# Two-layer stack of FFNs, token mixing, gated embeddings and RMS norms

A Trainium2 kernel in Tile, and a series of changes to it. Each change is traced through the code, then its result is given.

The activations stay in eight SBUF tiles `x` of 128 by 544, and weights are streamed through 85 shared slots, each split into a float32r high and low part so that three matmuls stand for one fp32 product. Every FFN begins with a few plain groups of ordinary products while background steps build normalised operands in `sets`; the remaining groups use seven products per pair of output blocks. Each weight unit of four blocks, or each product, calls `tick`, which runs the deferred steps in `later` and a share of the background list. Four two-bank PSUM tiles `ps` are handed out in rotation by `bank` and `ring_bank`. Accesses to a tile are tracked in the order in which the code emits them and get their waits from that order, so the result rests on which step is emitted first.

## The inputs

The reference program's inputs, by name, type and shape:

~~~text
x_prompt: float32 [1, 512, 1024]
x_sample: float32 [8, 4, 1024]
state_conv: float32 [2, 8, 2, 512]
state_pool: float32 [2, 8, 15, 512]
p_prompt: float32 [2, 1, 512, 256]
p_sample: float32 [2, 8, 4, 256]
g_ffn1: float32 [2, 1024]
w_ffn1_up: float32 [2, 1024, 5632]
w_ffn1_down: float32 [2, 2816, 1024]
g_mix: float32 [2, 1024]
w_in: float32 [2, 1024, 6144]
a_ln_g: float32 [2, 512]
a_ln_b: float32 [2, 512]
a_ws: float32 [2, 4, 128, 128]
a_bs: float32 [2, 4, 128]
a_out: float32 [2, 512, 1024]
b_conv: float32 [2, 3, 512]
b_out: float32 [2, 512, 1024]
c_w: float32 [2, 4, 128, 128]
c_scale: float32 [2, 512]
c_out: float32 [2, 512, 1024]
w_o: float32 [2, 1024, 1024]
g_ffn2: float32 [2, 1024]
w_ffn2_up: float32 [2, 1024, 5632]
w_ffn2_down: float32 [2, 2816, 1024]
g_ple: float32 [2, 1024]
w_ple_gate: float32 [2, 1024, 1024]
w_ple_proj: float32 [2, 256, 1024]
g_final: float32 [1024]
~~~

## The kernel

This version passes the check below.

~~~python
from collections import deque
import numpy as np
import concourse.bass as bass
import concourse.tile as tile
from concourse import mybir
F32 = mybir.dt.float32
F32R = mybir.dt.float32r
AF = mybir.ActivationFunctionType
ALU = mybir.AluOpType
PSUM = bass.MemoryType.PSUM
P = 128
L = 2
D = 1024
KD = D // P
SEQ = 512
NS = 8
TS = 4
T = SEQ + NS * TS
HT = T // 2
DFF = 2816
NFF = DFF // P
FF_PARTS = (4, 6, 6, 6)
NPLE = 2
G = 4
EPS = 1e-6
WINS = (2, 4, 8, 16)
LB = 15
CB = 2
PCOLS = LB + SEQ
QCOLS = NS * (LB + TS)
CCOLS = CB + SEQ
UC = 512
UT = UC // P
NSLOT = 85
LOADS = 5
USE_MERGE = 51
AHEAD = 5
MAX_AHEAD = 24
EXTRA = 0, 2, 0, 2, 0, 2, 2
N_PLAIN = 5, 4
FF_BG = 4
RMS_AT = 6, 13
RMS_AT0 = 7, 1
TOK0 = T - P
GN_FFN1, GN_MIX, GN_FFN2, GN_PLE = range(4)
PB_GF = L * 4 * KD
PB_CS = PB_GF + KD
PB_CW = PB_CS + L * G
PB_IC = PB_CW + L * 3 * G
PB_N = PB_IC + LB
SI_C = G * NS * CB
SI_N = SI_C + G * NS * LB
SO_CP = 0
SO_CS = SO_CP + G * CB
SO_CN = SO_CS + G * NS * CB
SO_PP = 0
SO_PS = SO_PP + G * LB
SO_PN = SO_PS + G * NS * LB
Z_U, Z_V, Z_B, Z_C, Z_XB, Z_XC, Z_G = 0, 4, 8, 12, 16, 20, 24
PRODUCTS = (("W21", "B11"), ("R3", "T2"), ("W22", "B21"), ("R1", "T1"), ("R2", "T3"), ("R4", "B22"), ("W12", "T4"))
N_WEIGHTS = L * (2 * (D * 2 * DFF + DFF * D) + D * 48 * P + 3 * SEQ * D + G * P * P + 2 * D * D + NPLE * P * D)
def _places(seq):
    places = []
    off = 0
    for i, (kind, spec) in enumerate(seq):
        if kind == "P" or spec[0] == 0:
            u0 = i
            at, off = off, off + P * UC * (1 if kind == "P" else 4)
        places.append((at, u0))
    assert off == N_WEIGHTS
    return places
class Null:
    def __getattr__(self, name):
        return self
    def __call__(self, *a, **k):
        return self
    def __getitem__(self, i):
        return self
NULL = Null()
class Kern:
    def __init__(self, nc, ins, outs, sb, pp, plan=None):
        self.nc, self.ins, self.outs = nc, ins, outs
        self.sb = sb
        self.dry = plan is None
        self.seq, self.use = ([], [0]) if self.dry else plan
        self.used = 0
        self.held = ()
        self.extra = 0
        self.names = 0
        self.free = deque(range(NSLOT))
        self.owner = {}
        self.x = [self.mk([P, T], f"x{i}") for i in range(KD)]
        self.ps = [pp.tile([P, 2, 512], F32, tag=f"ps{i}", name=f"ps{i}") for i in range(4)]
        self.psi = 0
        self.rstd = self.mk([P, T], "rstd")
        self.acc = self.mk([P, T], "acc")
        self.cols = self.mk([P, 40], "cols")
        self.ident = self.mk([P, P], "ident")
        self.ones = self.mk([P, P], "ones")
        self.par = self.mk([P, PB_N], "par")
        self.wst = self.mk([P, G, P], "wst")
        self.wsd = self.mk([P, G, NS * TS], "wsd")
        self.mv = self.mk([P, 5, 8], "mv")
        self.cst = self.mk([P, NS * (CB + TS)], "cst")
        self.cso = self.mk([P, SO_CN], "cso")
        self.u = -1
        self.cur = None
        self.left = 0
        self.n_st = [0, 0, 0, 0]
        self.raw = {}
        self.ops = {}
        self.start = True
        self.later = []
        self.bg = deque()
        self.bg_ticks = 1
        self.bg_credit = 0
        if not self.dry:
            self.places = _places(self.seq)
    def mk(self, shape, name, dt=F32):
        return self.sb.tile(shape, dt, tag=name, name=name)
    def slot(self, dt=F32, shape=(P, T)):
        self.used += 1
        if self.dry:
            self.use[-1] = max(self.use[-1], self.used)
            return NULL, 0
        return self.alloc(dt, shape)
    def alloc(self, dt, shape=(P, T)):
        i = self.free.popleft()
        self.names += 1
        return self.sb.tile(list(shape), dt, tag=f"s{i}", name=f"s{i}_{self.names}"), i
    def drop(self, *slots):
        self.used -= len(slots)
        if not self.dry:
            self.release(slots)
    def release(self, slots):
        self.free.extend(s[1] for s in slots)
    def bank(self, n=2):
        t = [self.ps[(self.psi + i) % 4] for i in range(n)]
        self.psi += n
        return t
    def tick(self):
        due = [f for n, f in self.later if n <= 1]
        self.later = [(n - 1, f) for n, f in self.later if n > 1]
        for f in due:
            f()
        self.bg_credit += len(self.bg) / self.bg_ticks
        self.bg_ticks = max(1, self.bg_ticks - 1)
        while self.bg and self.bg_credit > 0:
            self.bg_credit -= 1
            self.bg.popleft()()
    def background(self, fs, ticks):
        self.bg.extend(fs)
        self.bg_ticks = ticks
        self.bg_credit = 0
    def flush(self):
        while self.bg or self.later:
            while self.bg:
                self.bg.popleft()()
            self.tick()
    def weight(self, u):
        kind, spec = self.seq[u]
        return (PRODUCTS[spec[0]][0] if kind == "S" else ""), *self.places[u]
    def new_raw(self, w, u0, readers):
        t = self.alloc(F32)
        self.raw[w, u0] = [t, readers]
        return t[0][:, :UC]
    def read_raw(self, w, u0):
        return self.raw[w, u0][0][0][:, :UC]
    def done_raw(self, w, u0):
        r = self.raw[w, u0]
        r[1] -= 1
        if r[1] == 0:
            self.release((r[0],))
            del self.raw[w, u0]
    def load(self, u):
        w, at, u0 = self.weight(u)
        dma = self.nc.sync.dma_start
        def src(i=0, n=1):
            return self.ins["wts"][at:at + P * UC * n].rearrange("(p c) -> p c", c=UC * n)[:, i * UC:(i + 1) * UC]
        if w == "":
            dma(out=self.new_raw(w, u0, 1), in_=src())
        elif w in ("W12", "W21", "W22"):
            t = self.new_raw(w, u0, 1 if w == "W12" else 2)
            dma(out=t, in_=src(("W11", "W12", "W21", "W22").index(w), 4))
        if w in ("R3", "R2"):
            w = "R1" if w == "R3" else w
            t = self.new_raw(w, u0, 2 if w == "R1" else 1)
            dma(out=t, in_=src(0, 4))
            self.nc.gpsimd.dma_start(out=t, in_=src(1 if w == "R1" else 2, 4), accum_op=ALU.add)
    def split_add(self, u):
        w, _, u0 = self.weight(u)
        if w in ("R3", "R4"):
            a, b = ("R1", "W21") if w == "R3" else ("R3", "W22")
            self.nc.vector.tensor_add(self.new_raw(w, u0, 2 if w == "R3" else 1), self.read_raw(a, u0), self.read_raw(b, u0))
            self.done_raw(a, u0)
            self.done_raw(b, u0)
    def split_hi(self, u):
        w, _, u0 = self.weight(u)
        self.ops[u] = a, b = self.alloc(F32R), self.alloc(F32R)
        self.nc.scalar.activation(a[0][:, :UC], self.read_raw(w, u0), AF.Copy)
    def split_lo(self, u):
        w, _, u0 = self.weight(u)
        hi, lo = (t[0][:, :UC] for t in self.ops[u])
        self.nc.vector.tensor_sub(lo, self.read_raw(w, u0), hi.bitcast(F32))
        self.done_raw(w, u0)
    def stage(self, i):
        u = self.n_st[i]
        if i and self.n_st[i - 1] <= u:
            self.stage(i - 1)
        (self.load, self.split_add, self.split_hi, self.split_lo)[i](u)
        self.n_st[i] += 1
    def unit(self, entry):
        self.u += 1
        if self.dry:
            self.seq.append(entry)
            self.use.append(self.used)
            return NULL, NULL
        self.release(self.held)
        to = self.u + AHEAD
        for v in range(self.n_st[3], self.n_st[3] + self.extra):
            if to < v <= self.u + MAX_AHEAD and self.fits(v + 1):
                to = v
        for i, d in ((3, 0), (2, 1), (1, 2), (0, 2 + LOADS)):
            while self.n_st[i] <= min(to + d, len(self.seq) - 1):
                self.stage(i)
        self.held = self.ops.pop(self.u)
        return tuple(t[0][:, :UC] for t in self.held)
    def fits(self, v):
        return all(self.use[t + 1] + 2 * (v - t + 1) + LOADS + 4 <= NSLOT for t in range(self.u, min(v + 1, len(self.seq))))
    def take(self, name, l, k, m, n=1):
        if self.left == 0:
            entry = ["P", []] if self.dry else self.seq[self.u + 1]
            self.cur = self.unit(entry)
            self.tick()
            self.left = UT
        assert n <= self.left
        o = UT - self.left
        self.left -= n
        if self.dry:
            self.seq[-1][1].extend((name, l, k, m + i) for i in range(n))
        hi, lo = self.cur
        return hi[:, o * P:(o + n) * P], lo[:, o * P:(o + n) * P]
    def mm3(self, ps, w, xs, first, last):
        wh, wl = w
        xh, xl = xs
        for i, (a, b) in enumerate(((wl, xh), (wh, xh), (wh, xl))):
            for h in range(2):
                bh = b[h] if isinstance(b, tuple) else b[:, h * HT:(h + 1) * HT]
                self.nc.tensor.matmul(ps[:, h, :HT], a, bh,
                                      start=first and i == 0, stop=last and i == 2)
    def gemm(self, outs, kouter=False, hooks=()):
        pst = self.bank(len(outs))
        hooks = dict(hooks)
        n = 0
        if kouter:
            order = [(k, i) for k in range(len(outs[0][3])) for i in range(len(outs))]
        else:
            order = [(k, i) for i, o in enumerate(outs) for k in range(len(o[3]))]
        for k, i in order:
            name, l, m, xs, k0 = outs[i]
            self.mm3(pst[i], self.take(name, l, k0 + k, m), xs[k], k == 0, k == len(xs) - 1)
            n += 1
            if n in hooks:
                hooks[n]()
        return pst
    def mm_s(self, ps, w, xs, q, first, last):
        wh, wl = (a[:, q * P:(q + 1) * P] for a in w)
        xh, xl = xs
        for i, (a, b) in enumerate(((wl, xh), (wh, xh), (wh, xl))):
            self.nc.tensor.matmul(ps, a, b, start=first and i == 0, stop=last and i == 2)
    def s_unit(self, i, name, l, m1, m2):
        assert self.left == 0
        return self.unit(("S", (i, name, l, m1, m2)))
    @staticmethod
    def pv(ps):
        return ps[:, :, :HT]
    @staticmethod
    def v2(ap):
        return ap.rearrange("p (h c) -> p h c", h=2)
    def split_to(self, src, hi, lo, scale=None):
        nc = self.nc
        if scale is None:
            nc.scalar.activation(hi, src, AF.Copy)
            nc.vector.tensor_sub(lo, src, hi.bitcast(F32))
        else:
            nc.scalar.activation(hi, src, AF.Copy, scale=scale)
            nc.vector.scalar_tensor_tensor(lo, src, scale, hi.bitcast(F32), op0=ALU.mult, op1=ALU.subtract)
    def rpair(self):
        return self.slot(F32R), self.slot(F32R)
    def split_new(self, src, scale=None):
        a, b = self.rpair()
        hi, lo = a[0][:, :], b[0][:, :]
        self.split_to(src, hi, lo, scale)
        return (hi, lo), (a, b)
    def gain(self, l, which, m):
        o = (l * 4 + which) * KD + m
        return self.par[:, o:o + 1]
    def sumsq(self, m):
        nc = self.nc
        if m == 0:
            nc.scalar.activation(self.acc[:, :], self.x[m][:, :], AF.Square)
        else:
            s = self.slot()
            nc.scalar.activation(s[0][:, :], self.x[m][:, :], AF.Square)
            nc.vector.tensor_add(self.acc[:, :], self.acc[:, :], s[0][:, :])
            self.drop(s)
    def next_in(self, nxt, ms, gain):
        if gain is not None:
            for i in ms:
                ap, sl = self.split_new(self.x[i][:, :], gain(i))
                nxt[0].append(ap)
                nxt[1].extend(sl)
        for i in ms:
            self.sumsq(i)
    def s_inputs(self, gain, full=False):
        nc = self.nc
        h1, h2 = slice(0, HT), slice(HT, T)
        sets, tiles, sl, zs = [], [], [], []
        def steps(q):
            st = {}
            sets.append({})
            def load():
                st["e"] = [self.slot() for _ in range(2)]
                for i in range(2):
                    m = 2 * q + i
                    nc.vector.scalar_tensor_tensor(st["e"][i][0][:, :], self.x[m][:, :], gain(m), self.rstd[:, :],
                                                   op0=ALU.mult, op1=ALU.mult)
            def own(hi, lo=None):
                sl.extend((hi, lo) if lo else (hi,))
                return hi[0], (lo or hi)[0]
            def hi_b():
                E1, E2 = (e[0] for e in st["e"])
                a, b = own(*self.rpair()), own(*self.rpair())
                if full:
                    st["b"] = [(E1[:, :], a[0][:, :], a[1][:, :])]
                    tiles.append((a[0][:, :], a[1][:, :]))
                else:
                    z = self.slot(F32R)
                    zs.append(z)
                    z = z[0]
                    st["b"] = [(E1[:, h1], a[0][:, h1], a[1][:, h1]), (E1[:, h2], z[:, h1], z[:, h2])]
                    tiles.append(((a[0][:, h1], z[:, h1]), (a[1][:, h1], z[:, h2])))
                st["b"].append((E2[:, :], b[0][:, :], b[1][:, :]))
                tiles.append((b[0][:, :], b[1][:, :]))
                for src, hi, lo in st["b"]:
                    nc.scalar.activation(hi, src, AF.Copy)
                st["a"] = a
                for n, t, h in (("B11", a, h1), ("B21", b, h1), ("B22", b, h2)):
                    sets[q][n] = (t[0][:, h], t[1][:, h])
            def lo_b():
                for src, hi, lo in st["b"]:
                    nc.vector.tensor_sub(lo, src, hi.bitcast(F32))
            def sums():
                A, E = (e[0] for e in st["e"])
                st["t"] = self.slot()
                B = st["t"][0]
                nc.vector.tensor_sub(A[:, h1], A[:, h1], A[:, h2])
                nc.vector.tensor_sub(B[:, h2], A[:, h2], E[:, h2])
                nc.vector.tensor_add(B[:, h1], E[:, h2], A[:, h1])
                nc.vector.tensor_sub(A[:, h2], E[:, h1], B[:, h1])
                self.drop(st["e"][1])
            def hi_t():
                A, B = st["e"][0][0], st["t"][0]
                c = own(*self.rpair())
                if full:
                    d = own(*self.rpair())
                    t1, t4 = ((d[0][:, h], d[1][:, h]) for h in (h1, h2))
                    st["h"] = ((A[:, :], d[0][:, :], d[1][:, :]), (B[:, :], c[0][:, :], c[1][:, :]))
                else:
                    a, d = st["a"], own(self.slot(F32R))
                    t1, t4 = (a[0][:, h2], a[1][:, h2]), (d[0][:, h1], d[1][:, h2])
                    st["h"] = ((A[:, h1], *t1), (B[:, :], c[0][:, :], c[1][:, :]), (A[:, h2], *t4))
                for src, hi, lo in st["h"]:
                    nc.scalar.activation(hi, src, AF.Copy)
                sets[q].update(T1=t1, T2=(c[0][:, h1], c[1][:, h1]), T3=(c[0][:, h2], c[1][:, h2]), T4=t4)
            def lo_t():
                for src, hi, lo in st["h"]:
                    nc.vector.tensor_sub(lo, src, hi.bitcast(F32))
                self.drop(st["e"][0], st["t"])
            return load, hi_b, lo_b, sums, hi_t, lo_t
        fs = [steps(q) for q in range(KD // 2)]
        n = len(fs)
        def order(lo, hi):
            return [fs[d - i + lo][i] for d in range(n + hi - lo) for i in range(lo, hi) if 0 <= d - i + lo < n]
        return sets, tiles, sl, zs, order(0, 3) + order(3, 6)
    def tok0(self, i):
        return i * P if i < 4 else TOK0
    def inv_sqrt(self, v, s, r, t):
        nc = self.nc
        nc.scalar.activation(s, v, AF.Sqrt)
        nc.vector.reciprocal(r, s)
        nc.vector.tensor_mul(t, r, r)
        nc.vector.tensor_mul(t, t, v)
        nc.vector.tensor_scalar(t, t, -0.5, 1.5, op0=ALU.mult, op1=ALU.add)
        nc.vector.tensor_mul(r, r, t)
    def rms_sum(self, ps):
        nc = self.nc
        for i in range(5):
            t0 = self.tok0(i)
            nc.tensor.matmul(ps[:, i:i + 1], self.acc[:, t0:t0 + P], self.ones[:, 0:1], start=True, stop=True)
        v = self.cols[:, 0:5]
        r = self.cols[:, 16:21]
        nc.vector.tensor_scalar(v, ps[:, 0:5], 1.0 / D, EPS, op0=ALU.mult, op1=ALU.add)
        self.inv_sqrt(v, self.cols[:, 8:13], r, self.cols[:, 24:29])
        self.diag = self.slot()
        dg = self.diag[0]
        for i in range(4):
            nc.vector.tensor_scalar_mul(dg[:, i * P:(i + 1) * P], self.ident[:, :], r[:, i:i + 1])
        nc.vector.tensor_scalar_mul(dg[:, SEQ:], self.ident[:, P - NS * TS:], r[:, 4:5])
    def rms_bc(self, ps, pd):
        nc = self.nc
        for i in range(4):
            nc.tensor.matmul(ps[:, i * P:(i + 1) * P], self.ones[:, :], self.diag[0][:, i * P:(i + 1) * P], start=True, stop=True)
        nc.tensor.matmul(pd, self.ones[:, :], self.diag[0][:, SEQ:], start=True, stop=True)
        nc.scalar.activation(self.rstd[:, :SEQ], ps, AF.Copy)
        nc.scalar.activation(self.rstd[:, SEQ:], pd, AF.Copy)
        self.drop(self.diag)
    def rms_hooks(self, then=None):
        st = {}
        start, self.start = self.start, False
        def first():
            st["ps"], = self.bank(1)
            self.rms_sum(st["ps"][:, 0, :])
            if start:
                self.later.append((RMS_AT0[1], second))
        def second():
            self.rms_bc(st["ps"][:, 0, :], st["ps"][:, 1, :NS * TS])
            if then:
                self.background(*then)
        if start:
            self.later.append((RMS_AT0[0], first))
            return ()
        return tuple(zip(RMS_AT, (first, second)))
    def scaled(self, ps):
        t = self.slot()
        self.nc.vector.tensor_mul(self.v2(t[0][:, :]), self.pv(ps), self.v2(self.rstd[:, :]))
        return t
    def ring_bank(self):
        n = self.psi
        self.psi += 1
        return self.ps[n % 4][:, n // 4 % 2, :]
    def s_pair(self, name, l, m1, m2, sets, s1, s2):
        nc = self.nc
        h1, h2 = slice(0, HT), slice(HT, T)
        q_ = self.slot()
        q1, V = q_[0][:, h1], q_[0][:, h2]
        a, b = s1[0], s2[0]
        for i, (w, x) in enumerate(PRODUCTS):
            bk = self.ring_bank()[:, :HT]
            wt = self.s_unit(i, name, l, m1, m2)
            for q, xs in enumerate(sets):
                self.mm_s(bk, wt, xs[x], q, q == 0, q == len(sets) - 1)
            if w == "W21":
                nc.scalar.activation(q1, bk, AF.Copy)
            elif w == "R3":
                nc.vector.tensor_sub(V, bk, q1)
            elif w == "W22":
                nc.vector.tensor_add(b[:, h1], bk, q1)
            elif w == "R1":
                b5 = bk
            elif w == "R2":
                nc.vector.tensor_add(a[:, h1], bk, V)
                nc.vector.tensor_sub(V, V, b5)
                nc.vector.tensor_sub(a[:, h2], a[:, h1], b5)
            elif w == "R4":
                nc.vector.tensor_sub(b[:, h2], bk, V)
            else:
                nc.vector.tensor_add(a[:, h1], a[:, h1], bk)
            self.tick()
        self.drop(q_)
    def ff_group(self, up, l, j, xg, plain, hs, hsl, then=None, scaled=True):
        nc = self.nc
        t_, o_ = self.slot(), self.slot()
        t, o = t_[0], o_[0]
        a, b = self.rpair()
        hi, lo = a[0][:, :], b[0][:, :]
        hs.append((hi, lo))
        hsl.extend((a, b))
        def dz():
            nc.scalar.activation(t[:, :], t[:, :], AF.Silu)
        def d1():
            nc.vector.tensor_mul(o[:, :], o[:, :], t[:, :])
        def d2():
            nc.scalar.activation(hi, o[:, :], AF.Copy)
        def d3():
            nc.vector.tensor_sub(lo, o[:, :], hi.bitcast(F32))
            self.drop(t_, o_)
        if plain:
            start = self.start
            pg, pu = self.gemm([(up, l, j, xg, 0), (up, l, NFF + j, xg, 0)], kouter=plain == 1,
                               hooks=self.rms_hooks(then=then) if plain == 1 else ())
            def e0():
                nc.vector.tensor_mul(self.v2(t[:, :]), self.pv(pg), self.v2(self.rstd[:, :]))
            def ez():
                nc.scalar.activation(self.v2(t[:, :]), self.pv(pg), AF.Silu)
            def e1():
                nc.vector.tensor_mul(self.v2(o[:, :]), self.pv(pu), self.v2(t[:, :]))
            def e2():
                nc.vector.tensor_mul(o[:, :], o[:, :], self.rstd[:, :])
            fin = (e0, dz, e1, e2, d2, d3) if not scaled else (ez, e1, d2, d3)
            if start:
                def s0():
                    nc.scalar.activation(self.v2(t[:, :]), self.pv(pg), AF.Copy)
                    nc.scalar.activation(self.v2(o[:, :]), self.pv(pu), AF.Copy)
                def s1():
                    nc.vector.tensor_mul(t[:, :], t[:, :], self.rstd[:, :])
                def s2():
                    nc.vector.tensor_mul(o[:, :], o[:, :], t[:, :])
                fin = (s0,) + (None,) * (sum(RMS_AT0) - 5) + (s1, dz, s2, e2, d2, d3)
        else:
            self.s_pair(up, l, NFF + j, j, xg, o_, t_)
            fin = (dz, d1, d2, d3)
        self.later += [(1 + i, f) for i, f in enumerate(fin) if f]
    def ffn(self, l, which, xin, gin, gain, tail=None):
        nc = self.nc
        xg, xs = xin
        up, dn = f"w_ffn{which}_up", f"w_ffn{which}_down"
        nxt = ([], [])
        sets, xr, sl, zs, steps = self.s_inputs(gin)
        plain = N_PLAIN[0 if self.start else 1]
        then = steps, UT * plain - FF_BG - (sum(RMS_AT0) - 4 if self.start else 0)
        def down(m, hs, hsl, j0, last=False):
            pst = self.gemm([(dn, l, m, hs, j0), (dn, l, m + 1, hs, j0)], kouter=last and m == 0)
            for i in range(2):
                xm = self.v2(self.x[m + i][:, :])
                nc.vector.scalar_tensor_tensor(xm, self.pv(pst[i]), 0.5, xm, op0=ALU.mult, op1=ALU.add)
            if last:
                self.next_in(nxt, (m, m + 1), gain)
                if m == 0 and tail:
                    tail()
            if m == KD - 2:
                self.drop(*hsl)
        todo = deque()
        j0 = 0
        self.extra = EXTRA[0]
        for n in FF_PARTS:
            hs, hsl = [], []
            items = len(todo)
            for i in range(n):
                j = j0 + i
                if j == plain:
                    self.flush()
                if xg is not xr and len(xr) == KD:
                    xg = xr
                    self.drop(*xs)
                if j == plain:
                    self.drop(*zs)
                if j < plain:
                    self.ff_group(up, l, j, xg, 1 + j, hs, hsl, then, xg is xr)
                else:
                    self.ff_group(up, l, j, sets, 0, hs, hsl)
                while j >= plain and len(todo) > items * (n - 1 - i) // n:
                    down(*todo.popleft())
            todo.extend((m, hs, hsl, j0) for m in range(0, KD, 2))
            j0 += n
        self.flush()
        self.drop(*sl)
        self.extra = EXTRA[1]
        while todo:
            down(*todo.popleft(), last=True)
        return nxt
    def layer_consts(self, l):
        nc = self.nc
        q = nc.gpsimd
        nc.sync.dma_start(out=self.wst[:, :, :], in_=self.ins["wst"][l])
        nc.sync.dma_start(out=self.wsd[:, :, :], in_=self.ins["wsd"][l])
        q.affine_select(self.wst[:, :, :], self.wst[:, :, :], pattern=[[0, G], [1, P]],
                        compare_op=ALU.is_ge, fill=0.0, base=0, channel_multiplier=-1)
        q.affine_select(self.wsd[:, :, :], self.wsd[:, :, :], pattern=[[0, G], [1, NS * TS]],
                        compare_op=ALU.is_ge, fill=0.0, base=P - NS * TS, channel_multiplier=-1)
        wsd4 = self.wsd[:, :, :].rearrange("p g (n t) -> p g n t", t=TS)
        q.affine_select(wsd4, wsd4, pattern=[[0, G], [-TS, NS], [0, TS]],
                        compare_op=ALU.is_ge, fill=0.0, base=-(P - NS * TS), channel_multiplier=1)
    @staticmethod
    def nt(ap, t):
        return ap.rearrange("p (n t) -> p n t", t=t)
    def to_seq(self, ps, buf, sbuf, lb, scale=True):
        nc = self.nc
        r = self.rstd
        n1 = SEQ - HT
        sv = self.nt(sbuf, lb + TS)
        parts = ((buf[:, lb:lb + HT], ps[:, 0, :HT], r[:, :HT]),
                 (buf[:, lb + HT:lb + SEQ], ps[:, 1, :n1], r[:, HT:SEQ]),
                 (sv[:, :, lb:], self.nt(ps[:, 1, n1:HT], TS), self.nt(r[:, SEQ:], TS)))
        for o, i, f in parts:
            if scale:
                nc.vector.tensor_mul(o, i, f)
            else:
                nc.scalar.activation(o, i, AF.Copy)
        return sv
    def mix(self, l, xin, gin, gain):
        nc = self.nc
        xg, xs = xin
        st_in = self.slot()
        nc.gpsimd.dma_start(out=st_in[0][:, :SI_N], in_=self.ins["st_in"][l])
        sets, xr, sl, _, steps = self.s_inputs(gin, True)
        def W(z):
            return ("w_in", l, z, xg, 0)
        def W2(z):
            return ("w_in", l, z, xr, 0)
        def pair(z1, z2):
            s1, s2 = self.slot(), self.slot()
            self.s_pair("w_in", l, z1, z2, sets, s1, s2)
            return s1, s2
        yb, yb_s, conv = [], [], {}
        def conv_in(j, c_, x_):
            c, x = c_[0], x_[0]
            sv = self.nt(self.cst[:, :], CB + TS)
            nc.vector.memset(x[:, :CB], 0.0)
            nc.vector.tensor_mul(x[:, CB:CCOLS], x[:, CB:CCOLS], c[:, :SEQ])
            nc.vector.tensor_mul(sv[:, :, CB:], sv[:, :, CB:], self.nt(c[:, SEQ:T], TS))
            o = j * NS * CB
            nc.scalar.activation(self.cso[:, SO_CP + j * CB:SO_CP + (j + 1) * CB], x[:, CCOLS - CB:CCOLS], AF.Copy)
            o = SO_CS + j * NS * CB
            nc.scalar.activation(self.nt(self.cso[:, o:o + NS * CB], CB), sv[:, :, TS:], AF.Copy)
            ys = self.nt(c[:, SEQ:T], TS)
            for k in range(3):
                o = PB_CW + (l * 3 + k) * G + j
                wk = self.par[:, o:o + 1]
                if k == 0:
                    nc.scalar.activation(c[:, :SEQ], x[:, 0:SEQ], AF.Copy, scale=wk)
                    nc.scalar.activation(ys, sv[:, :, 0:TS], AF.Copy, scale=wk)
                else:
                    nc.vector.scalar_tensor_tensor(c[:, :SEQ], x[:, k:k + SEQ], wk, c[:, :SEQ], op0=ALU.mult, op1=ALU.add)
                    nc.vector.scalar_tensor_tensor(ys, sv[:, :, k:k + TS], wk, ys, op0=ALU.mult, op1=ALU.add)
            self.drop(x_)
            conv[j] = c_
        def conv_x(j, ps):
            x_ = self.slot()
            sv = self.to_seq(ps, x_[0], self.cst[:, :], CB)
            o = j * NS * CB
            nc.scalar.activation(sv[:, :, :CB], self.nt(st_in[0][:, o:o + NS * CB], CB), AF.Copy)
            return x_
        def gate_b(j, ps):
            b_ = self.slot()
            b = b_[0]
            nc.vector.tensor_mul(self.v2(b[:, :]), self.pv(ps), self.v2(conv[j][0][:, :]))
            ap, sl = self.split_new(b[:, :])
            yb.append(ap)
            yb_s.extend(sl)
            self.drop(b_, conv.pop(j))
        self.extra = EXTRA[2]
        pc, px = self.gemm([W(Z_C), W(Z_XB)], kouter=True, hooks=self.rms_hooks(then=(steps, 24)))
        conv_in(0, self.scaled(pc), conv_x(0, px))
        for j in range(1, G):
            pc1, = self.gemm([W(Z_C + j)])
            c_ = self.scaled(pc1)
            px1, = self.gemm([W(Z_XB + j)])
            conv_in(j, c_, conv_x(j, px1))
        assert len(xr) == KD
        self.drop(*xs)
        def row(name):
            t = self.slot()
            nc.gpsimd.dma_start(out=t[0][:, :SEQ], in_=self.ins[name][l:l + 1, :].partition_broadcast(P))
            return t
        rows = [row("a_ln_g"), row("a_ln_b")]
        vslots = self.bank(3)
        vb = [vslots[i // 2][:, i % 2, :] for i in range(5)]
        self.extra = EXTRA[3]
        for k in range(KD):
            wh, wl = self.take("w_in", l, k, Z_V, 4)
            xh, xl = xr[k]
            for i in range(5):
                t0 = self.tok0(i)
                for q, (a, b) in enumerate(((xh, wl), (xh, wh), (xl, wh))):
                    nc.tensor.matmul(vb[i], a[:, t0:t0 + P], b, start=(k == 0 and q == 0), stop=(k == KD - 1 and q == 2))
        vs = [self.slot() for _ in range(5)]
        vt = [s[0] for s in vs]
        mv = self.mv
        def v_in(i):
            nc.scalar.activation(vt[i][:, :SEQ], vb[i], AF.Gelu_apprx_tanh)
            nc.vector.bn_stats(mv[:, i, 2:8], vt[i][:, :SEQ])
            nc.vector.bn_aggr(mv[:, i, 0:2], mv[:, i, 2:8])
        def v_stat():
            cv = mv[:, :, 2]
            nc.vector.tensor_scalar_add(cv, mv[:, :, 1], EPS)
            self.inv_sqrt(cv, mv[:, :, 3], mv[:, :, 4], mv[:, :, 5])
        def v_norm(i):
            t = vt[i][:, :SEQ]
            nc.vector.tensor_scalar(t, t, mv[:, i, 0:1], mv[:, i, 4:5], op0=ALU.subtract, op1=ALU.mult)
            nc.vector.tensor_mul(t, t, rows[0][0][:, :SEQ])
        def v_bias(i):
            t = vt[i][:, :SEQ]
            nc.vector.tensor_add(t, t, rows[1][0][:, :SEQ])
            if i == 4:
                nc.gpsimd.dma_start(out=self.outs["cv"][l], in_=vt[4][P - NS * TS:, :SEQ])
                self.drop(rows[0], rows[1])
        for i in range(5):
            v_in(i)
        for j in range(G):
            pb, = self.gemm([W2(Z_B + j)])
            gate_b(j, pb)
        macc, merged, merged_s = [], [], []
        def merge(m):
            a, b = self.rpair()
            hi, lo, src = a[0][:, :], b[0][:, :], macc[m][0][:, :]
            merged.append((hi, lo))
            merged_s.extend((a, b))
            def fin():
                nc.vector.tensor_sub(lo, src, hi.bitcast(F32))
                self.drop(macc[m])
            self.later += [(1, lambda: nc.scalar.activation(hi, src, AF.Copy)), (2, fin)]
        def branch(br, ys, wn, mid=None):
            for m in range(0, KD, 2):
                ts = pair(Z_G + br * KD + m, Z_G + br * KD + m + 1)
                for t_ in ts:
                    nc.scalar.activation(t_[0][:, :], t_[0][:, :], AF.Sigmoid)
                if m == 0 and mid:
                    mid()
                for i, t_ in enumerate(ts):
                    t = t_[0]
                    py, = self.gemm([(wn, l, m + i, ys, 0)])
                    nc.vector.tensor_mul(self.v2(t[:, :]), self.pv(py), self.v2(t[:, :]))
                    if len(macc) < KD:
                        macc.append(t_)
                        continue
                    mc = macc[m + i][0]
                    nc.vector.tensor_add(mc[:, :], mc[:, :], t[:, :])
                    self.drop(t_)
                    if br == 0 and self.used < USE_MERGE and len(merged) == m + i:
                        merge(m + i)
        def conv_done():
            nc.gpsimd.dma_start(out=self.outs["co"][l], in_=self.cso[:, :])
        self.flush()
        self.background([v_stat] + [lambda i=i, f=f: f(i) for i in range(5) for f in (v_norm, v_bias)], 30)
        self.extra = EXTRA[4]
        branch(1, yb, "b_out", conv_done)
        self.drop(*yb_s)
        pooled, pooled_s = {}, {}
        st_po = self.slot()
        po = st_po[0]
        def pool_in(j, ps, st):
            st["sl"] = [self.slot() for _ in range(4)]
            buf, sm = st["sl"][0][0], st["sl"][3][0]
            nc.vector.memset(buf[:, :LB], 0.0)
            sv = st["sv"] = self.to_seq(ps, buf, sm[:, :QCOLS], LB, False)
            o = SI_C + j * NS * LB
            nc.scalar.activation(sv[:, :, :LB], self.nt(st_in[0][:, o:o + NS * LB], LB), AF.Copy)
            nc.scalar.activation(po[:, SO_PP + j * LB:SO_PP + (j + 1) * LB], buf[:, PCOLS - LB:PCOLS], AF.Copy)
            o = SO_PS + j * NS * LB
            nc.scalar.activation(self.nt(po[:, o:o + NS * LB], LB), sv[:, :, TS:], AF.Copy)
        def pool_mean(j, st):
            win = WINS[j]
            buf, ta, tb, sm = (t[0] for t in st["sl"])
            cur, scur = buf, sm[:, :QCOLS]
            w = 1
            tmp = [(ta, sm[:, QCOLS:2 * QCOLS]), (tb, sm[:, 2 * QCOLS:3 * QCOLS])]
            while w < win:
                nx, snx = tmp[0]
                tmp.reverse()
                nc.vector.tensor_add(nx[:, 2 * w - 1:PCOLS], cur[:, 2 * w - 1:PCOLS], cur[:, w - 1:PCOLS - w])
                nc.vector.tensor_add(snx[:, 2 * w - 1:QCOLS], scur[:, 2 * w - 1:QCOLS], scur[:, w - 1:QCOLS - w])
                cur, scur = nx, snx
                w *= 2
            out = st["out"] = tmp[0][0]
            cs = self.nt(scur, LB + TS)
            nc.vector.scalar_tensor_tensor(out[:, :SEQ], cur[:, LB:PCOLS], 1.0 / win, buf[:, LB:PCOLS],
                                           op0=ALU.mult, op1=ALU.subtract)
            nc.vector.scalar_tensor_tensor(self.nt(out[:, SEQ:T], TS), cs[:, :, LB:], 1.0 / win,
                                           st["sv"][:, :, LB:], op0=ALU.mult, op1=ALU.subtract)
            h = win - 1
            nc.vector.tensor_mul(out[:, :h], cur[:, LB:LB + h], self.par[:, PB_IC:PB_IC + h])
            nc.vector.tensor_sub(out[:, :h], out[:, :h], buf[:, LB:LB + h])
            st["o"] = next(t for t in st["sl"] if t[0] is out)
            self.drop(*(t for t in st["sl"] if t is not st["o"]))
        def pool_out(j, st):
            ap, ps_ = self.split_new(st["out"][:, :])
            pooled[j] = ap
            pooled_s[j] = ps_
            self.drop(st["o"])
            if len(pooled) == G:
                nc.gpsimd.dma_start(out=self.outs["po"][l], in_=po[:, :SO_PN])
                self.drop(st_po, st_in)
        yc, yc_s = [], []
        def c_mix():
            for j in range(G):
                pc, = self.gemm([("c_w", l, 0, [pooled[j]], j)])
                t_ = self.slot()
                o = PB_CS + l * G + j
                nc.vector.tensor_scalar_mul(self.v2(t_[0][:, :]), self.pv(pc), self.par[:, o:o + 1])
                self.drop(*pooled_s[j])
                ap, sl = self.split_new(t_[0][:, :])
                yc.append(ap)
                yc_s.extend(sl)
                self.drop(t_)
        for j in (3, 2, 1, 0):
            st = {}
            pj, = self.gemm([W2(Z_XC + j)])
            pool_in(j, pj, st)
            self.background([lambda j=j, st=st: pool_mean(j, st), lambda j=j, st=st: pool_out(j, st)], 3)
        self.flush()
        us = []
        def u_in(j):
            pu, = self.gemm([W2(Z_U + j)])
            t_ = self.slot()
            nc.scalar.activation(self.v2(t_[0][:, :]), self.pv(pu), AF.Gelu_apprx_tanh)
            us.append(t_)
        def c_mid():
            c_mix()
            u_in(0)
        branch(2, yc, "c_out", c_mid)
        self.drop(*yc_s)
        ya, ya_s = [], []
        def spatial(g):
            pm, = self.bank(1)
            gc = slice(g * P, (g + 1) * P)
            for n in range(4):
                nc.tensor.matmul(pm[:, 0, n * P:(n + 1) * P], vt[n][:, gc], self.wst[:, g, :], start=True, stop=True)
            s0 = P - NS * TS
            nc.tensor.matmul(pm[:, 1, :NS * TS], vt[4][s0:, gc], self.wsd[s0:, g, :], start=True, stop=True)
            t_ = self.slot()
            t = t_[0]
            bs = rows[0][0][:, gc]
            nc.vector.tensor_add(self.nt(t[:, :SEQ], P), self.nt(pm[:, 0, :], P), bs.unsqueeze(1).to_broadcast([P, 4, P]))
            nc.vector.tensor_add(self.nt(t[:, SEQ:T], TS), self.nt(pm[:, 1, :NS * TS], TS),
                                 bs[:, :TS].unsqueeze(1).to_broadcast([P, NS, TS]))
            nc.vector.tensor_mul(t[:, :], t[:, :], us[g][0][:, :])
            self.drop(us[g])
            ap, sl = self.split_new(t[:, :])
            ya.append(ap)
            ya_s.extend(sl)
            self.drop(t_)
            if g == G - 1:
                self.drop(rows[0], *vs)
                if l + 1 < L:
                    self.layer_consts(l + 1)
        self.flush()
        rows[:] = [row("a_bs")]
        for j in range(G):
            if j:
                u_in(j)
                spatial(j - 1)
        branch(0, ya, "a_out", lambda: spatial(G - 1))
        self.drop(*ya_s)
        self.drop(*sl)
        for m in range(len(merged), KD):
            merge(m)
        self.flush()
        nxt = ([], [])
        self.extra = EXTRA[5]
        for m in range(0, KD, 2):
            pst = self.gemm([("w_o", l, m, merged, 0), ("w_o", l, m + 1, merged, 0)], kouter=(m == 0))
            for i in range(2):
                xm = self.x[m + i]
                nc.vector.tensor_add(self.v2(xm[:, :]), self.pv(pst[i]), self.v2(xm[:, :]))
            self.next_in(nxt, (m, m + 1), gain)
        self.drop(*merged_s)
        return nxt
    def ple_inputs(self, l):
        nc = self.nc
        self.pp_in = ([], [])
        for k in range(NPLE):
            t = self.slot()
            nc.gpsimd.dma_start(out=t[0][:, :], in_=self.ins["pT"][l, k])
            ap, sl = self.split_new(t[0][:, :])
            self.pp_in[0].append(ap)
            self.pp_in[1].extend(sl)
            self.drop(t)
    def ple(self, l, xin, gain):
        nc = self.nc
        xg, xs = xin
        pp, pp_s = self.pp_in
        nxt = ([], [])
        def gate(m, ps):
            t_ = self.scaled(ps)
            nc.scalar.activation(t_[0][:, :], t_[0][:, :], AF.Sigmoid)
            return t_
        def proj(m, t_):
            py, = self.gemm([("w_ple_proj", l, m, pp, 0)])
            t = t_[0]
            nc.vector.tensor_mul(self.v2(t[:, :]), self.pv(py), self.v2(t[:, :]))
            nc.vector.tensor_add(self.x[m][:, :], self.x[m][:, :], t[:, :])
            self.drop(t_)
            self.next_in(nxt, (m,), gain)
        def W(m):
            return ("w_ple_gate", l, m, xg, 0)
        self.extra = EXTRA[6]
        p0, p1 = self.gemm([W(0), W(1)], kouter=True, hooks=self.rms_hooks())
        p2, = self.gemm([W(2)])
        self.flush()
        ts = [gate(m, ps) for m, ps in ((0, p0), (1, p1), (2, p2))]
        for m in range(3):
            proj(m, ts[m])
        for m in range(3, KD):
            ps, = self.gemm([W(m)])
            proj(m, gate(m, ps))
        self.drop(*xs)
        self.drop(*pp_s)
        return nxt
    def run(self):
        nc = self.nc
        nc.gpsimd.memset(self.ones[:, :], 1.0)
        nc.gpsimd.affine_select(self.ident[:, :], self.ones[:, :], pattern=[[1, P]], compare_op=ALU.is_equal,
                                fill=0.0, base=0, channel_multiplier=-1)
        def gain(l, which):
            return lambda m: self.gain(l, which, m)
        nc.scalar.dma_start(out=self.par[:, :], in_=self.ins["par"])
        for k in range(KD):
            if k in (0, 3, 5, 7) and not self.dry:
                self.stage(0)
            (nc.scalar if k % 2 else nc.sync).dma_start(out=self.x[k][:, :], in_=self.ins["xT"][k])
        xg = ([], [])
        for k in range(KD):
            if k % 2 == 0 and not self.dry:
                self.stage(3)
            ap, sl = self.split_new(self.x[k][:, :], self.gain(0, GN_FFN1, k))
            xg[0].append(ap)
            xg[1].extend(sl)
        self.later += [(1 + k // 2, lambda k=k: self.sumsq(k)) for k in range(KD)]
        self.background([lambda: self.layer_consts(0)], 3)
        for l in range(L):
            xg = self.ffn(l, 1, xg, gain(l, GN_FFN1), gain(l, GN_MIX))
            xg = self.mix(l, xg, gain(l, GN_MIX), gain(l, GN_FFN2))
            xg = self.ffn(l, 2, xg, gain(l, GN_FFN2), gain(l, GN_PLE), lambda: self.ple_inputs(l))
            xg = self.ple(l, xg, gain(l + 1, GN_FFN1) if l + 1 < L else None)
        for _, f in self.rms_hooks():
            f()
        self.flush()
        for m in range(KD):
            t = self.slot()
            nc.vector.scalar_tensor_tensor(t[0][:, :], self.x[m][:, :], self.par[:, PB_GF + m:PB_GF + m + 1],
                                           self.rstd[:, :], op0=ALU.mult, op1=ALU.mult)
            (nc.scalar if m % 2 else nc.sync).dma_start(out=self.outs["yT"][m], in_=t[0][:, :])
            self.drop(t)
def _plan():
    k = Kern(NULL, NULL, NULL, NULL, NULL)
    k.run()
    return k.seq, k.use
def _layout(inputs, seq):
    a = {k: np.asarray(v) for k, v in inputs.items()}
    f32 = np.float32
    def block(name, l, k, m):
        if name == "c_w":
            return a[name][l, k + m]
        return a[name][l, k * P:(k + 1) * P, m * P:(m + 1) * P]
    parts = []
    for kind, spec in seq:
        if kind == "P":
            part = [block(*s) for s in spec]
        elif spec[0] == 0:
            _, name, l, m1, m2 = spec
            part = [block(name, l, 2 * q + i, m) for m in (m1, m2) for i in range(2) for q in range(KD // 2)]
        else:
            continue
        parts.append(np.concatenate(part, 1).ravel())
    wts = np.concatenate(parts)
    tok = np.concatenate([a["x_prompt"].reshape(SEQ, D), a["x_sample"].reshape(NS * TS, D)], 0)
    xT = np.ascontiguousarray(tok.T).reshape(KD, P, T)
    p = np.concatenate([a["p_prompt"].reshape(L, SEQ, -1), a["p_sample"].reshape(L, NS * TS, -1)], 1)
    pT = np.ascontiguousarray(p.transpose(0, 2, 1)).reshape(L, NPLE, P, T)
    gn = np.stack([a["g_ffn1"], a["g_mix"], a["g_ffn2"], a["g_ple"]], 1)
    par = np.concatenate([
        gn.reshape(L * 4 * KD, P).T,
        a["g_final"].reshape(KD, P).T,
        a["c_scale"].reshape(L * G, P).T,
        a["b_conv"].reshape(L * 3 * G, P).T,
        np.tile((1.0 / np.arange(1, LB + 1)).astype(f32), (P, 1)),
    ], 1)
    sc = a["state_conv"].reshape(L, NS, CB, G, P).transpose(0, 4, 3, 1, 2).reshape(L, P, -1)
    sp = a["state_pool"].reshape(L, NS, LB, G, P).transpose(0, 4, 3, 1, 2).reshape(L, P, -1)
    ws = a["a_ws"]
    wst = ws.transpose(0, 3, 1, 2)
    wsd = np.tile(ws[:, :, :TS, :TS].transpose(0, 3, 1, 2), (1, P // TS, 1, NS))
    c = np.ascontiguousarray
    return {
        "wts": wts, "xT": xT, "pT": pT, "par": c(par), "st_in": c(np.concatenate([sc, sp], 2)),
        "wst": c(wst), "wsd": c(wsd), "a_ln_g": c(a["a_ln_g"]), "a_ln_b": c(a["a_ln_b"]),
        "a_bs": c(a["a_bs"].reshape(L, -1)),
    }
_IN = {
    "wts": (N_WEIGHTS,), "xT": (KD, P, T), "pT": (L, NPLE, P, T), "par": (P, PB_N), "st_in": (L, P, SI_N),
    "wst": (L, P, G, P), "wsd": (L, P, G, NS * TS), "a_ln_g": (L, SEQ), "a_ln_b": (L, SEQ), "a_bs": (L, SEQ),
}
_OUT = {"yT": (KD, P, T), "co": (L, P, SO_CN), "po": (L, P, SO_PN), "cv": (L, NS * TS, SEQ)}
def kernel(**inputs):
    import concourse.bacc as bacc
    from concourse.bass_utils import run_bass_kernel_spmd
    plan = _plan()
    nc = bacc.Bacc("TRN2", target_bir_lowering=False, num_devices=1)
    ins = {n: nc.dram_tensor(f"in_{n}", s, F32, kind="ExternalInput").ap() for n, s in _IN.items()}
    outs = {n: nc.dram_tensor(f"out_{n}", s, F32, kind="ExternalOutput").ap() for n, s in _OUT.items()}
    with tile.TileContext(nc) as tc:
        with tc.tile_pool(name="sb", bufs=1) as sb, tc.tile_pool(name="pp", bufs=1, space=PSUM) as pp:
            with tc.manual_schedule():
                Kern(nc, ins, outs, sb, pp, plan).run()
    arrays = {f"in_{n}": v for n, v in _layout(inputs, plan[0]).items()}
    r = run_bass_kernel_spmd(nc, [arrays], core_ids=[0]).results[0]
    y = r["out_yT"].reshape(D, T).T
    co, po = r["out_co"], r["out_po"]
    def state(st, o, b, t):
        s = st[:, :, o:o + G * b * t].reshape(L, P, G, b, t)
        return np.ascontiguousarray(s.transpose(0, 3, 4, 2, 1)).reshape(L, b, t, G * P)
    return (
        np.ascontiguousarray(y[:SEQ]).reshape(1, SEQ, D),
        np.ascontiguousarray(y[SEQ:]).reshape(NS, TS, D),
        state(co, SO_CP, 1, CB), state(co, SO_CS, NS, CB), state(po, SO_PP, 1, LB), state(po, SO_PS, NS, LB),
        r["out_cv"].reshape(L, NS, TS, SEQ),
    )
~~~

## The check

Each version is built for the chip and then run in the instruction-level simulator with its race detector on. The run must end, and the outputs must be finite and agree with the reference within bounds. A version can fail by a data race (a PSUM bank conflict among them), a semaphore race, a deadlock, NaN or inf, wrong values, a read of memory that it has not written, or a refusal by the build. The simulator fills memory that was never written with NaN and refuses most reads of bytes that still belong to an earlier tile. Tile gives a tile its slot at its first write; tiles of one tag take their slots in the order in which the code first writes them, while other ready work may be reordered; a deadlock over slots is found when the kernel is built.

## Change 1, to the kernel above

~~~diff
--- before.py
+++ after.py
@@ -37,10 +37,10 @@
 AHEAD = 5
 MAX_AHEAD = 24
 EXTRA = 0, 2, 0, 2, 0, 2, 2
-N_PLAIN = 5, 4
-FF_BG = 4
+N_PLAIN = 4
+FF_BG = 3
 RMS_AT = 6, 13
-RMS_AT0 = 7, 1
+RMS_AT0 = 16, 2
 TOK0 = T - P
 GN_FFN1, GN_MIX, GN_FFN2, GN_PLE = range(4)
 PB_GF = L * 4 * KD
@@ -428,8 +428,7 @@
             if then:
                 self.background(*then)
         if start:
-            self.later.append((RMS_AT0[0], first))
-            return ()
+            return ((RMS_AT0[0], first),)
         return tuple(zip(RMS_AT, (first, second)))
     def scaled(self, ps):
         t = self.slot()
@@ -499,14 +498,7 @@
                 nc.vector.tensor_mul(o[:, :], o[:, :], self.rstd[:, :])
             fin = (e0, dz, e1, e2, d2, d3) if not scaled else (ez, e1, d2, d3)
             if start:
-                def s0():
-                    nc.scalar.activation(self.v2(t[:, :]), self.pv(pg), AF.Copy)
-                    nc.scalar.activation(self.v2(o[:, :]), self.pv(pu), AF.Copy)
-                def s1():
-                    nc.vector.tensor_mul(t[:, :], t[:, :], self.rstd[:, :])
-                def s2():
-                    nc.vector.tensor_mul(o[:, :], o[:, :], t[:, :])
-                fin = (s0,) + (None,) * (sum(RMS_AT0) - 5) + (s1, dz, s2, e2, d2, d3)
+                fin = (None,) * (RMS_AT0[1] - 1) + fin
         else:
             self.s_pair(up, l, NFF + j, j, xg, o_, t_)
             fin = (dz, d1, d2, d3)
@@ -517,8 +509,7 @@
         up, dn = f"w_ffn{which}_up", f"w_ffn{which}_down"
         nxt = ([], [])
         sets, xr, sl, zs, steps = self.s_inputs(gin)
-        plain = N_PLAIN[0 if self.start else 1]
-        then = steps, UT * plain - FF_BG - (sum(RMS_AT0) - 4 if self.start else 0)
+        then = steps, UT * N_PLAIN - FF_BG
         def down(m, hs, hsl, j0, last=False):
             pst = self.gemm([(dn, l, m, hs, j0), (dn, l, m + 1, hs, j0)], kouter=last and m == 0)
             for i in range(2):
@@ -538,18 +529,18 @@
             items = len(todo)
             for i in range(n):
                 j = j0 + i
-                if j == plain:
+                if j == N_PLAIN:
                     self.flush()
                 if xg is not xr and len(xr) == KD:
                     xg = xr
                     self.drop(*xs)
-                if j == plain:
+                if j == N_PLAIN:
                     self.drop(*zs)
-                if j < plain:
+                if j < N_PLAIN:
                     self.ff_group(up, l, j, xg, 1 + j, hs, hsl, then, xg is xr)
                 else:
                     self.ff_group(up, l, j, sets, 0, hs, hsl)
-                while j >= plain and len(todo) > items * (n - 1 - i) // n:
+                while len(todo) > items * (n - 1 - i) // n:
                     down(*todo.popleft())
             todo.extend((m, hs, hsl, j0) for m in range(0, KD, 2))
             j0 += n
@@ -562,8 +553,8 @@
     def layer_consts(self, l):
         nc = self.nc
         q = nc.gpsimd
-        nc.sync.dma_start(out=self.wst[:, :, :], in_=self.ins["wst"][l])
-        nc.sync.dma_start(out=self.wsd[:, :, :], in_=self.ins["wsd"][l])
+        q.dma_start(out=self.wst[:, :, :], in_=self.ins["wst"][l])
+        q.dma_start(out=self.wsd[:, :, :], in_=self.ins["wsd"][l])
         q.affine_select(self.wst[:, :, :], self.wst[:, :, :], pattern=[[0, G], [1, P]],
                         compare_op=ALU.is_ge, fill=0.0, base=0, channel_multiplier=-1)
         q.affine_select(self.wsd[:, :, :], self.wsd[:, :, :], pattern=[[0, G], [1, NS * TS]],
@@ -789,18 +780,10 @@
             pool_in(j, pj, st)
             self.background([lambda j=j, st=st: pool_mean(j, st), lambda j=j, st=st: pool_out(j, st)], 3)
         self.flush()
-        us = []
-        def u_in(j):
-            pu, = self.gemm([W2(Z_U + j)])
-            t_ = self.slot()
-            nc.scalar.activation(self.v2(t_[0][:, :]), self.pv(pu), AF.Gelu_apprx_tanh)
-            us.append(t_)
-        def c_mid():
-            c_mix()
-            u_in(0)
-        branch(2, yc, "c_out", c_mid)
+        branch(2, yc, "c_out", c_mix)
         self.drop(*yc_s)
         ya, ya_s = [], []
+        us = []
         def spatial(g):
             pm, = self.bank(1)
             gc = slice(g * P, (g + 1) * P)
@@ -827,8 +810,11 @@
         self.flush()
         rows[:] = [row("a_bs")]
         for j in range(G):
+            pu, = self.gemm([W2(Z_U + j)])
+            t_ = self.slot()
+            nc.scalar.activation(self.v2(t_[0][:, :]), self.pv(pu), AF.Gelu_apprx_tanh)
+            us.append(t_)
             if j:
-                u_in(j)
                 spatial(j - 1)
         branch(0, ya, "a_out", lambda: spatial(G - 1))
         self.drop(*ya_s)
@@ -879,11 +865,11 @@
         p2, = self.gemm([W(2)])
         self.flush()
         ts = [gate(m, ps) for m, ps in ((0, p0), (1, p1), (2, p2))]
-        for m in range(3):
+        for m in range(KD):
+            if len(ts) < min(m + 2, KD):
+                ps, = self.gemm([W(m + 1)])
+                ts.append(gate(m + 1, ps))
             proj(m, ts[m])
-        for m in range(3, KD):
-            ps, = self.gemm([W(m)])
-            proj(m, gate(m, ps))
         self.drop(*xs)
         self.drop(*pp_s)
         return nxt
@@ -896,17 +882,19 @@
             return lambda m: self.gain(l, which, m)
         nc.scalar.dma_start(out=self.par[:, :], in_=self.ins["par"])
         for k in range(KD):
-            if k in (0, 3, 5, 7) and not self.dry:
+            (nc.scalar if k % 2 else nc.sync).dma_start(out=self.x[k][:, :], in_=self.ins["xT"][k])
+            if k % 2 == 0 and not self.dry:
                 self.stage(0)
-            (nc.scalar if k % 2 else nc.sync).dma_start(out=self.x[k][:, :], in_=self.ins["xT"][k])
         xg = ([], [])
         for k in range(KD):
-            if k % 2 == 0 and not self.dry:
-                self.stage(3)
             ap, sl = self.split_new(self.x[k][:, :], self.gain(0, GN_FFN1, k))
             xg[0].append(ap)
             xg[1].extend(sl)
-        self.later += [(1 + k // 2, lambda k=k: self.sumsq(k)) for k in range(KD)]
+            if k < 4 and not self.dry:
+                self.stage(3)
+            if k:
+                self.sumsq(k - 1)
+        self.sumsq(KD - 1)
         self.background([lambda: self.layer_consts(0)], 3)
         for l in range(L):
             xg = self.ffn(l, 1, xg, gain(l, GN_FFN1), gain(l, GN_MIX))
~~~

The change gives the first FFN four plain groups, moves its RMS sum to the end of the first gemm and drops the early copies out of PSUM, reorders start-up staging, `u_in` and PLE gates, and moves the `layer_consts` DMAs to the GpSimd queue. Two things are to be checked: whether `second` writes `rstd` before the first group's `e0` reads it, and whether `pg` and `pu` stay unoverwritten until `e0` and `e1` read them.

`rms_hooks` returns `((RMS_AT0[0], first),)` with `RMS_AT0 = 16, 2`, and the first gemm makes 16 `mm3` calls over ticks 1 to 4, so `first` runs after its last matmul. `acc` is complete, because `run` calls `sumsq` for all eight tiles before `ffn`. `first` appends `(2, second)` to `later`; `ff_group` then appends its steps behind one `None`, which gives `(2, e0)`. Both fall due on tick 6, and `tick` keeps list order, so `second` writes `rstd` before `e0` reads it.

`bank` hands out `ps[0]` and `ps[1]` as `pg` and `pu`, `ps[2]` to `first`, then `ps[3]` and `ps[0]` to the second group. That group has `kouter` false: its eight gate blocks go to `ps[3]`, and `ps[0]` is written only after tick 7. `e0` reads `ps[0]` on tick 6. `e1` reads `ps[1]` on tick 8, and the third group, on `ps[1]` and `ps[2]`, starts with tick 9. Both reads are emitted before the overwriting matmuls, which therefore wait for them.

Verdict: it passes the check.

Result: the version passed the check.

## Change 2, to the kernel above

~~~diff
--- before.py
+++ after.py
@@ -499,14 +499,7 @@
                 nc.vector.tensor_mul(o[:, :], o[:, :], self.rstd[:, :])
             fin = (e0, dz, e1, e2, d2, d3) if not scaled else (ez, e1, d2, d3)
             if start:
-                def s0():
-                    nc.scalar.activation(self.v2(t[:, :]), self.pv(pg), AF.Copy)
-                    nc.scalar.activation(self.v2(o[:, :]), self.pv(pu), AF.Copy)
-                def s1():
-                    nc.vector.tensor_mul(t[:, :], t[:, :], self.rstd[:, :])
-                def s2():
-                    nc.vector.tensor_mul(o[:, :], o[:, :], t[:, :])
-                fin = (s0,) + (None,) * (sum(RMS_AT0) - 5) + (s1, dz, s2, e2, d2, d3)
+                fin = (None,) * (sum(RMS_AT0) - 4) + fin
         else:
             self.s_pair(up, l, NFF + j, j, xg, o_, t_)
             fin = (dz, d1, d2, d3)
~~~

The change removes the first plain group's early copies of `pg` and `pu` out of PSUM and instead delays its usual finishing steps by `sum(RMS_AT0) - 4` ticks. Two things are to be checked: whether `second` has written `rstd` before the delayed `e0` reads it, and whether the banks in `ps` holding `pg` and `pu` are not handed out again before `e0` and `e1` read them.

With `RMS_AT0 = 7, 1`, `first` fires on tick 7 and appends `(1, second)`, so `second` writes `rstd` on tick 8. The first gemm takes ticks 1 to 4, and four `None` entries then stand ahead of `e0`, which falls on tick 9 and `e1` on tick 11. `rstd` is written in time.

The first group holds `ps[0]` as `pg` and `ps[1]` as `pu`; the second group takes `ps[2]` and `ps[3]`. `psi` is 4 when `first` calls `self.bank(1)`, so it receives `ps[0]`. On tick 7 `rms_sum` writes five columns there, and on tick 8 `rms_bc` fills 512 columns of half 0 and 32 of half 1. `e0` on tick 9 then reads broadcast norms where gate products stood.

The third group gets `ps[1]` and `ps[2]`. Its eight gate blocks go into `ps[1]` between ticks 9 and 11, so `e1` multiplies by another group's gate. All accesses are ordered and finite, but `hs` of group 0 is wrong, and `down` adds it into every `x` tile.

Verdict: it gives wrong values.

Result: the version gave wrong values.

~~~text
output 0 (1, 512, 1024): relative error 1.904e-01 (under 2e-2 is asked for); farthest at (0, 32, 311): 1.0749762058258057 for -0.11852134764194489
output 1 (8, 4, 1024): relative error 1.677e-01 (under 2e-2 is asked for); farthest at (5, 1, 47): -1.1291759014129639 for -0.2292204201221466
output 2 (2, 1, 2, 512): relative error 1.864e-01 (under 2e-2 is asked for); farthest at (1, 0, 1, 303): -1.1086241006851196 for -2.327726364135742
output 3 (2, 8, 2, 512): relative error 1.511e-01 (under 2e-2 is asked for); farthest at (1, 5, 0, 382): 1.420976161956787 for 2.568830966949463
output 4 (2, 1, 15, 512): relative error 1.238e-01 (under 2e-2 is asked for); farthest at (1, 0, 7, 296): 1.2137705087661743 for 0.5936497449874878
[cut]
~~~

## Change 3, to the kernel above

~~~diff
--- before.py
+++ after.py
@@ -549,7 +549,7 @@
                     self.ff_group(up, l, j, xg, 1 + j, hs, hsl, then, xg is xr)
                 else:
                     self.ff_group(up, l, j, sets, 0, hs, hsl)
-                while j >= plain and len(todo) > items * (n - 1 - i) // n:
+                while len(todo) > items * (n - 1 - i) // n:
                     down(*todo.popleft())
             todo.extend((m, hs, hsl, j0) for m in range(0, KD, 2))
             j0 += n
@@ -562,8 +562,8 @@
     def layer_consts(self, l):
         nc = self.nc
         q = nc.gpsimd
-        nc.sync.dma_start(out=self.wst[:, :, :], in_=self.ins["wst"][l])
-        nc.sync.dma_start(out=self.wsd[:, :, :], in_=self.ins["wsd"][l])
+        q.dma_start(out=self.wst[:, :, :], in_=self.ins["wst"][l])
+        q.dma_start(out=self.wsd[:, :, :], in_=self.ins["wsd"][l])
         q.affine_select(self.wst[:, :, :], self.wst[:, :, :], pattern=[[0, G], [1, P]],
                         compare_op=ALU.is_ge, fill=0.0, base=0, channel_multiplier=-1)
         q.affine_select(self.wsd[:, :, :], self.wsd[:, :, :], pattern=[[0, G], [1, NS * TS]],
~~~

The change lets `down` run during plain groups as well, and issues the `wst` and `wsd` loads of `layer_consts` from the GpSimd queue instead of the sync queue. Two things are to be checked: whether every `hs` pair of the first part is written before the earlier `down` reads it, and whether the loads of `wst` and `wsd` stay ordered against their `affine_select` calls and the previous layer's readers.

In the first FFN `plain` is 5, and four `down` items wait in `todo` during group `j == 4`. There `4 > 4 * 5 // 6` holds once, so one `down` follows that group's gemm, which ends after tick 20. It reads the pairs of groups 0 to 3. Groups 0 and 1 run `d3` on tick 14 and group 2 on tick 18. Group 3, on `xr`, ends tick 16 and runs `ez`, `e1`, `d2` and `d3` on ticks 17 to 20. All four pairs are written before the `down` gemm emits a matmul. In the other FFNs `plain` is 4, and `todo` is empty while `j < 4`.

The loads and the `affine_select` calls name the same tiles, so each select waits for the load's completion semaphore. The Trainium skill's DMA page says a GpSimd load posts 16 increments, each after that engine's data, so this wait needs no queue order. The readers are the matmuls of `spatial`, and `layer_consts(l + 1)` is called after the last of them, at `g == G - 1`. The new loads therefore wait for TensorE.

Verdict: it passes the check.

Result: the version passed the check.

## Change 4, to the kernel above

~~~diff
--- before.py
+++ after.py
@@ -38,7 +38,7 @@
 MAX_AHEAD = 24
 EXTRA = 0, 2, 0, 2, 0, 2, 2
 N_PLAIN = 5, 4
-FF_BG = 4
+FF_BG = 3
 RMS_AT = 6, 13
 RMS_AT0 = 7, 1
 TOK0 = T - P
@@ -549,7 +549,7 @@
                     self.ff_group(up, l, j, xg, 1 + j, hs, hsl, then, xg is xr)
                 else:
                     self.ff_group(up, l, j, sets, 0, hs, hsl)
-                while j >= plain and len(todo) > items * (n - 1 - i) // n:
+                while len(todo) > items * (n - 1 - i) // n:
                     down(*todo.popleft())
             todo.extend((m, hs, hsl, j0) for m in range(0, KD, 2))
             j0 += n
@@ -879,11 +879,11 @@
         p2, = self.gemm([W(2)])
         self.flush()
         ts = [gate(m, ps) for m, ps in ((0, p0), (1, p1), (2, p2))]
-        for m in range(3):
+        for m in range(KD):
+            if len(ts) < min(m + 2, KD):
+                ps, = self.gemm([W(m + 1)])
+                ts.append(gate(m + 1, ps))
             proj(m, ts[m])
-        for m in range(3, KD):
-            ps, = self.gemm([W(m)])
-            proj(m, gate(m, ps))
         self.drop(*xs)
         self.drop(*pp_s)
         return nxt
~~~

The change lets `down` run during plain groups, spreads the `s_inputs` steps over one more tick, and computes each later PLE gate one step ahead of its `proj`. Two things are to be checked: whether `lo_b` has written each low half in `xr` before a plain group's matmul reads it, and whether the first part's `hs` pairs are complete when the earlier `down` reads them.

`s_inputs` lists 24 steps, with `hi_b` of the last `q` tenth and `lo_b` of `q` 0 to 3 at places 6, 9, 11 and 12. In the first FFN `second` starts them on tick 8 with 20 - 3 - 4 = 13 ticks. The credit runs two steps on each of ticks 8 to 12, one on tick 13 and two on tick 14. `xr` thus has eight tiles after tick 12, and group 3 uses them. Its gemm calls tick 13 before `k = 0`, which runs the eleventh step, and tick 14 before `k = 4`, which runs the twelfth. The lows of `k` 4 and 5 come from the eleventh, those of 6 and 7 from the twelfth, so each precedes its read. In later FFNs the steps start on tick 5 and `lo_b` ends on tick 11, before group 3 starts with tick 13.

The one earlier `down` follows group `j == 4`, whose gemm spans ticks 17 to 20. Groups 0 and 1 run `d3` on tick 14, group 2 on 18, and group 3 on 20. All four `hs` pairs are complete.

Verdict: it passes the check.

Result: the version passed the check.

## Change 5, to the kernel above

~~~diff
--- before.py
+++ after.py
@@ -896,17 +896,19 @@
             return lambda m: self.gain(l, which, m)
         nc.scalar.dma_start(out=self.par[:, :], in_=self.ins["par"])
         for k in range(KD):
-            if k in (0, 3, 5, 7) and not self.dry:
+            (nc.scalar if k % 2 else nc.sync).dma_start(out=self.x[k][:, :], in_=self.ins["xT"][k])
+            if k % 2 == 0 and not self.dry:
                 self.stage(0)
-            (nc.scalar if k % 2 else nc.sync).dma_start(out=self.x[k][:, :], in_=self.ins["xT"][k])
         xg = ([], [])
         for k in range(KD):
-            if k % 2 == 0 and not self.dry:
-                self.stage(3)
             ap, sl = self.split_new(self.x[k][:, :], self.gain(0, GN_FFN1, k))
             xg[0].append(ap)
             xg[1].extend(sl)
-        self.later += [(1 + k // 2, lambda k=k: self.sumsq(k)) for k in range(KD)]
+            if k < 4 and not self.dry:
+                self.stage(3)
+            if k:
+                self.sumsq(k - 1)
+        self.sumsq(KD - 1)
         self.background([lambda: self.layer_consts(0)], 3)
         for l in range(L):
             xg = self.ffn(l, 1, xg, gain(l, GN_FFN1), gain(l, GN_MIX))
~~~

The change issues each x load before the `stage(0)` beside it, runs `stage(3)` after each of the first four input splits, and calls `sumsq` directly at start-up instead of through `later`. Two things are to be checked: whether `acc` holds all eight squares, added in order, before `rms_sum` reads it, and whether the regrouped `stage` calls and `sumsq` slots never reuse a slot still to be read.

The loop calls `self.sumsq(k - 1)` for `k` from 1 to 7, and `self.sumsq(KD - 1)` follows it. `sumsq(0)` writes `acc` with a Square activation, and each later call adds its square to `acc` by `tensor_add`, so the eight terms enter in index order. All of this is emitted before `self.ffn`. `first` is put into `later` with count 7 inside the first group, so `rms_sum` reads `acc` on tick 7, after the last add, and its matmuls wait on that add.

`free` starts with 85 slots and works as a queue: `popleft` takes the head and `release` appends at the tail. Start-up takes four raw slots in `stage(0)`, sixteen for the input pairs, eight for the operands of four `stage(3)` calls, and seven for `sumsq` of tiles 1 to 7. That is 35, so `s0` to `s34` are each taken once and none is reused before the first gemm. Each release is emitted after the last reader: `done_raw` follows the `tensor_sub`, and `self.drop(s)` follows the `tensor_add`.

Verdict: it passes the check.

Result: the version passed the check.

## Change 6, to the kernel above

~~~diff
--- before.py
+++ after.py
@@ -549,7 +549,7 @@
                     self.ff_group(up, l, j, xg, 1 + j, hs, hsl, then, xg is xr)
                 else:
                     self.ff_group(up, l, j, sets, 0, hs, hsl)
-                while j >= plain and len(todo) > items * (n - 1 - i) // n:
+                while len(todo) > items * (n - 1 - i) // n:
                     down(*todo.popleft())
             todo.extend((m, hs, hsl, j0) for m in range(0, KD, 2))
             j0 += n
~~~

The change removes the `j >= plain` condition, so queued `down` calls may also run after a plain group. Two things are to be checked: whether every `load` step of `s_inputs` has read its `self.x` tiles before the earlier `down` updates them, and whether the deferred `d2` and `d3` steps have written every `hs` pair of the first part before that `down` multiplies by it.

`plain` is 5 in the first FFN, and after group `j == 4` the test `4 > 4 * 5 // 6` is true once, so `down` for `x[0]` and `x[1]` follows tick 20. In later FFNs `plain` is 4 and `todo` is empty for `j < 4`, so nothing moves there. The 24 background steps start on tick 8 with 12 ticks, two per tick. The four `load` steps stand at places 1, 2, 4 and 7, so the last reads `self.x` on tick 11. The update of `x` is emitted after the `down` gemm, and its write waits for those reads.

`down` multiplies by the pairs of groups 0 to 3. Group 0's list puts `d3` ten ticks after tick 4, and group 1's puts it six after tick 8, which is tick 14 for both. Group 2 ends tick 12 and reaches `d3` on tick 18. `xr` is full after tick 12, so group 3 has the short list `(ez, e1, d2, d3)` on ticks 17 to 20. Every high and low half is therefore written before the first `down` matmul.

Verdict: it passes the check.

Result: the version passed the check.
